# A change to a kernel

A Trainium2 kernel in Tile. Each change is traced through the code before it is run; then its result is given, and at the end why.

## The reference

~~~python
import jax, jax.numpy as jnp
from jax import lax
import numpy as np
D_MODEL = 2048
BATCH = 1
SEQ = 256
DEPTH = 2
HEAD_DIM = 128
ATTN_WIDTH = D_MODEL // 2
N_Q_HEADS = ATTN_WIDTH // HEAD_DIM
N_KV_HEADS = max(1, N_Q_HEADS // 4)
GQA_GROUP = N_Q_HEADS // N_KV_HEADS
KV_WIDTH = N_KV_HEADS * HEAD_DIM
WINDOW = 128
BLOCK = 128
GMLP_WIDTH = D_MODEL - ATTN_WIDTH
GMLP_HEAD_DIM = 128
N_GMLP_HEADS = GMLP_WIDTH // GMLP_HEAD_DIM
CHUNK = 128
IN_WIDTH = ATTN_WIDTH + 2 * KV_WIDTH + 2 * GMLP_WIDTH
D_FF = 5632
CONV_WIDTH = 3
ROPE_THETA = 10000.0
EPS = 1e-6
MASK_VALUE = -1e30
kernel_name = "hybrid_window_gqa_sgu_convffn_encoder"
def rms_norm(x, g):
    xf = x.astype(jnp.float32)
    y = xf * lax.rsqrt(jnp.mean(xf * xf, axis=-1, keepdims=True) + EPS)
    return (y * g.astype(jnp.float32)).astype(x.dtype)
def layer_norm(x, g, b):
    xf = x.astype(jnp.float32)
    mu = jnp.mean(xf, axis=-1, keepdims=True)
    xc = xf - mu
    y = xc * lax.rsqrt(jnp.mean(xc * xc, axis=-1, keepdims=True) + EPS)
    return (y * g.astype(jnp.float32) + b.astype(jnp.float32)).astype(x.dtype)
def rope_tables(seq):
    inv_freq = ROPE_THETA ** (-jnp.arange(0, HEAD_DIM, 2, dtype=jnp.float32) / HEAD_DIM)
    ang = jnp.arange(seq, dtype=jnp.float32)[:, None] * inv_freq[None, :]
    return jnp.cos(ang), jnp.sin(ang)
def apply_rope(x, cos, sin):
    xf = x.astype(jnp.float32)
    x1, x2 = jnp.split(xf, 2, axis=-1)
    c = cos[None, :, None, :]
    s = sin[None, :, None, :]
    return jnp.concatenate([x1 * c - x2 * s, x2 * c + x1 * s], axis=-1).astype(x.dtype)
def banded_window_attention(q, k, v, sink):
    B, S, _, D = q.shape
    nb = S // BLOCK
    qb = q.reshape(B, nb, BLOCK, N_KV_HEADS, GQA_GROUP, D)
    def band(t):
        tp = jnp.pad(t, ((0, 0), (BLOCK, BLOCK), (0, 0), (0, 0)))
        tp = tp.reshape(B, nb + 2, BLOCK, N_KV_HEADS, D)
        return jnp.concatenate([tp[:, :-2], tp[:, 1:-1], tp[:, 2:]], axis=2)
    kb, vb = band(k), band(v)
    s = jnp.einsum('bnqhgd,bnkhd->bnhgqk', qb, kb).astype(jnp.float32) * (D ** -0.5)
    blk = jnp.arange(nb)[:, None, None]
    q_pos = blk * BLOCK + jnp.arange(BLOCK)[None, :, None]
    k_pos = blk * BLOCK - BLOCK + jnp.arange(3 * BLOCK)[None, None, :]
    valid = (jnp.abs(k_pos - q_pos) <= WINDOW) & (k_pos >= 0) & (k_pos < S)
    s = jnp.where(valid[None, :, None, None], s, MASK_VALUE)
    sk = sink.astype(jnp.float32).reshape(N_KV_HEADS, GQA_GROUP)[None, None, :, :, None, None]
    m = jnp.maximum(jnp.max(s, axis=-1, keepdims=True), sk)
    p = jnp.exp(s - m)
    probs = p / (jnp.sum(p, axis=-1, keepdims=True) + jnp.exp(sk - m))
    out = jnp.einsum('bnhgqk,bnkhd->bnqhgd', probs.astype(v.dtype), vb)
    return out.reshape(B, S, N_Q_HEADS * D)
def chunked_spatial_gating(u, v, ln_g, ln_b, w_s, b_s):
    B, S, _ = u.shape
    nc = S // CHUNK
    vn = layer_norm(v, ln_g, ln_b).reshape(B, nc, CHUNK, N_GMLP_HEADS, GMLP_HEAD_DIM)
    f = jnp.einsum('hpq,bcqhd->bcphd', w_s, vn) + b_s.T[None, None, :, :, None]
    return u * f.reshape(B, S, GMLP_WIDTH)
def depthwise_conv_centred(h, w, b):
    S = h.shape[1]
    half = CONV_WIDTH // 2
    hp = jnp.pad(h, ((0, 0), (half, half), (0, 0)))
    out = b
    for t in range(CONV_WIDTH):
        out = out + hp[:, t:t + S] * w[t]
    return out
def conv_gated_ffn(h, w_up, conv_w, conv_b, w_down):
    a = depthwise_conv_centred(h @ w_up, conv_w, conv_b)
    g, u = jnp.split(a, 2, axis=-1)
    return (jax.nn.silu(g) * u) @ w_down
def setup_inputs(seed: int = 0) -> dict:
    key = jax.random.key(seed)
    ks = jax.random.split(key, 20)
    f32 = jnp.float32
    nrm = lambda k, shape, scale: jax.random.normal(k, shape, f32) * scale
    res_scale = (2.0 * DEPTH) ** -0.5
    return {
        "x": jax.random.normal(ks[0], (BATCH, SEQ, D_MODEL), f32),
        "norm1_g": 1.0 + nrm(ks[1], (DEPTH, D_MODEL), 0.02),
        "w_in": nrm(ks[2], (DEPTH, D_MODEL, IN_WIDTH), D_MODEL ** -0.5),
        "q_norm_g": 1.0 + nrm(ks[3], (DEPTH, HEAD_DIM), 0.02),
        "k_norm_g": 1.0 + nrm(ks[4], (DEPTH, HEAD_DIM), 0.02),
        "sink": nrm(ks[5], (DEPTH, N_Q_HEADS), 0.5),
        "sgu_ln_g": 1.0 + nrm(ks[6], (DEPTH, GMLP_WIDTH), 0.02),
        "sgu_ln_b": nrm(ks[7], (DEPTH, GMLP_WIDTH), 0.02),
        "w_s": nrm(ks[8], (DEPTH, N_GMLP_HEADS, CHUNK, CHUNK), 0.5 * CHUNK ** -0.5),
        "b_s": 1.0 + nrm(ks[9], (DEPTH, N_GMLP_HEADS, CHUNK), 0.02),
        "attn_out_g": 1.0 + nrm(ks[10], (DEPTH, ATTN_WIDTH), 0.02),
        "sgu_out_g": 1.0 + nrm(ks[11], (DEPTH, GMLP_WIDTH), 0.02),
        "w_o": nrm(ks[12], (DEPTH, D_MODEL, D_MODEL), D_MODEL ** -0.5 * res_scale),
        "norm2_g": 1.0 + nrm(ks[13], (DEPTH, D_MODEL), 0.02),
        "w_up": nrm(ks[14], (DEPTH, D_MODEL, 2 * D_FF), D_MODEL ** -0.5),
        "conv_w": nrm(ks[15], (DEPTH, CONV_WIDTH, 2 * D_FF), CONV_WIDTH ** -0.5),
        "conv_b": nrm(ks[16], (DEPTH, 2 * D_FF), 0.01),
        "w_down": nrm(ks[17], (DEPTH, D_FF, D_MODEL), D_FF ** -0.5 * res_scale),
    }
def reference(x, norm1_g, w_in, q_norm_g, k_norm_g, sink, sgu_ln_g, sgu_ln_b, w_s, b_s,
              attn_out_g, sgu_out_g, w_o, norm2_g, w_up, conv_w, conv_b, w_down):
    B, S, _ = x.shape
    cos, sin = rope_tables(S)
    splits = [ATTN_WIDTH, ATTN_WIDTH + KV_WIDTH, ATTN_WIDTH + 2 * KV_WIDTH,
              ATTN_WIDTH + 2 * KV_WIDTH + GMLP_WIDTH]
    for l in range(DEPTH):
        h = rms_norm(x, norm1_g[l])
        q, k, v, gu, gv = jnp.split(h @ w_in[l], splits, axis=-1)
        q = apply_rope(rms_norm(q.reshape(B, S, N_Q_HEADS, HEAD_DIM), q_norm_g[l]), cos, sin)
        k = apply_rope(rms_norm(k.reshape(B, S, N_KV_HEADS, HEAD_DIM), k_norm_g[l]), cos, sin)
        v = v.reshape(B, S, N_KV_HEADS, HEAD_DIM)
        attn = banded_window_attention(q, k, v, sink[l])
        sgu = chunked_spatial_gating(jax.nn.gelu(gu), jax.nn.gelu(gv),
                                     sgu_ln_g[l], sgu_ln_b[l], w_s[l], b_s[l])
        mixed = jnp.concatenate([rms_norm(attn, attn_out_g[l]), rms_norm(sgu, sgu_out_g[l])], axis=-1)
        x = x + mixed @ w_o[l]
        x = x + conv_gated_ffn(rms_norm(x, norm2_g[l]), w_up[l], conv_w[l], conv_b[l], w_down[l])
    return x
_drawn_inputs = setup_inputs
def setup_inputs(seed=0):
    import zlib
    import numpy as np
    out = dict(_drawn_inputs(seed))
    spreads = {}
    factors = {'norm1_g': 3.239,
     'q_norm_g': 8.0,
     'k_norm_g': 8.0,
     'sink': 8.0,
     'sgu_ln_g': 8.0,
     'sgu_ln_b': 8.0,
     'b_s': 7.399,
     'attn_out_g': 6.052,
     'sgu_out_g': 6.297,
     'norm2_g': 5.563,
     'conv_b': 8.0}
    for name, (base, spread) in spreads.items():
        noise = np.random.default_rng([zlib.crc32(name.encode()), seed]).standard_normal(out[name].shape)
        drawn = base * np.exp(spread * noise) if base else spread * noise
        out[name] = __import__('jax').numpy.asarray(drawn.astype(out[name].dtype))
    for name, factor in factors.items():
        out[name] = (out[name] * factor).astype(out[name].dtype)
    return out
~~~

## The kernel

This version passes the check below.

~~~python
from contextlib import ExitStack
import concourse.bass as bass
import concourse.tile as tile
from concourse import mybir
from concourse.masks import make_identity
from concourse._compat import with_exitstack
F32 = mybir.dt.float32
F32R = mybir.dt.float32r
AF = mybir.ActivationFunctionType
ALU = mybir.AluOpType
AX = mybir.AxisListType
P = 128
D = 2048
SEQ = 256
DEPTH = 2
DFF = 5632
HD = 128
NQ = 8
EPS = 1e-6
MASKED = -1e30
NK = D // P
NF = DFF // P
W = 512
KB = 4
UW = 256
UB = 8
AHEAD = 100000
WARM = 9
C_N1, C_AG, C_SG, C_N2, C_CW = 0, 16, 24, 32, 48
N_COL = 48 + 4 * 2 * NF
R_QG, R_KG, R_SINK, R_LG, R_LB, R_BS = 0, 128, 256, 264, 264 + 1024, 264 + 2048
@with_exitstack
def encoder(ctx: ExitStack, tc: tile.TileContext, xT, x, w_in, w_gu, w_o, w_up, w_down, wsT, pcol, prow, rope, out):
    nc = tc.nc
    pool = lambda name, bufs, **kw: ctx.enter_context(tc.tile_pool(name=name, bufs=bufs, **kw))
    const = pool("const", 1)
    lay = pool("lay", 2)
    slots = pool("slots", 43)
    rowp = pool("rowp", 4)
    evp = pool("evp", 4)
    rawp = pool("rawp", 3)
    hip = pool("hip", 4)
    lop = pool("lop", 4)
    scr = pool("scr", 4)
    small = pool("small", 2)
    mmp = pool("mmp", 3, space=bass.MemoryType.PSUM)
    tpp = pool("tpp", 2, space=bass.MemoryType.PSUM)
    def sl(shape, dt=F32):
        return slots.tile(shape, dt, tag="sl", name="sl")
    def row(tag):
        return rowp.tile([P, W], F32, tag=tag, name=tag)
    def ev():
        return evp.tile([P, 2, SEQ], F32, tag="ev", name="ev")
    def sc(shape):
        return scr.tile(shape, F32, tag="sc", name="sc")
    def st(shape, tag):
        return small.tile(shape, F32, tag=tag, name=tag)
    def mm():
        return mmp.tile([P, 2, W], F32, tag="mm", name="mm")
    def tp(shape):
        return tpp.tile(shape, F32, tag="tp", name="tp")
    xr = const.tile([P, 2, D], F32, tag="xr", name="xr")
    def urgent():
        return tc.high_priority(offset=AHEAD)
    def load_first(dst, src):
        tc.keep_in_program_order(nc.sync.dma_start(dst, src))
    with urgent():
        pc = lay.tile([P, N_COL], F32, tag="pc", name="pc")
        nc.scalar.dma_start(pc[:, :C_CW], pcol[0, :, :C_CW])
    ones = const.tile([P, P], F32, tag="ones", name="ones")
    with urgent():
        nc.vector.memset(ones, 1.0)
        warm = tp([P, P])
        for _ in range(WARM):
            nc.tensor.matmul(warm, ones, ones, start=True, stop=True)
        xs = [sl([P, 2, SEQ]) for _ in range(2)]
        first_raws = [rawp.tile([P, 4 * W], F32, tag="raw", name="raw") for _ in range(2)]
        for k in range(KB):
            load_first(xs[k // 2][:, k % 2, :], xT[:, k, :])
            load_first(first_raws[0][:, k * W : (k + 1) * W], w_in[0, 2, :, k * W : (k + 1) * W])
        for k in range(KB):
            load_first(first_raws[1][:, k * W : (k + 1) * W], w_in[0, 0, :, k * W : (k + 1) * W])
    mhalf = const.tile([P, 8], F32, tag="mhalf", name="mhalf")
    nc.scalar.activation(mhalf, ones[:, :8], AF.Copy, scale=-0.5)
    def lo_part(lo, part, hi):
        nc.vector.tensor_tensor(out=lo, in0=part, in1=hi.bitcast(F32), op=ALU.subtract)
    def split_weights(src, loaded=None, later=None):
        n = src.shape[-1]
        with urgent():
            raw = loaded
            if raw is None:
                raw = rawp.tile([P, 4 * W], F32, tag="raw", name="raw")
                nc.sync.dma_start(raw[:, :n], src)
            step = 2 * W if loaded is None else W
            his, los = [], []
            for h in range(0, n, 2 * W):
                hi = hip.tile([P, 2 * W], F32R, tag="hi", name="hi")
                lo = lop.tile([P, 2 * W], F32R, tag="lo", name="lo") if later is None else None
                for a in range(0, 2 * W, step):
                    part = raw[:, h + a : h + a + step]
                    cs = slice(a, a + step)
                    nc.scalar.activation(hi[:, cs], part, AF.Copy)
                    if later is None:
                        lo_part(lo[:, cs], part, hi[:, cs])
                    else:
                        later.append((part, hi[:, cs]))
                his.append(hi)
                los.append(lo)
        return his, los
    def split_later(later):
        los = []
        with urgent():
            for part, hi in later:
                lo = lop.tile([P, 2 * W], F32R, tag="lo", name="lo")
                lo_part(lo, part, hi)
                los.append(lo)
        return los
    def latest(engine=mybir.EngineType.PE):
        return next(i for i in reversed(nc.cur_bb.bb.instructions) if i.engine == engine)
    waiting = []
    def let_in():
        while waiting:
            with tc.issue_after(latest()), urgent():
                waiting.pop(0)()
    def rows_by_cols(ps, acts, src, first, last, raw=None, apart=False):
        his, los = split_weights(src, raw)
        def product(m, kk, part):
            cs = slice(kk % 2 * W, (kk % 2 + 1) * W)
            w = (his if part < 2 else los)[kk // 2][:, cs]
            nc.tensor.matmul(
                ps[m], acts[kk][:, part % 2, m * P : (m + 1) * P], w,
                start=first and kk == 0 and part == 0, stop=last and kk == KB - 1 and part == 2,
            )
        if apart:
            for m in range(2):
                for kk in range(KB):
                    for part in range(3):
                        product(m, kk, part)
            return
        for kk in range(KB):
            for m in range(2):
                product(m, kk, 0)
                product(m, kk, 1)
            for m in range(2):
                product(m, kk, 2)
            if kk == 1:
                let_in()
    def unit(acts, w):
        ps = mm()
        his, los = [], []
        for b in range(0, NK, UB):
            h, lo = split_weights(w[:, b * UW : (b + UB) * UW])
            his += h
            los += lo
        def tile_of(tiles, k, i):
            c = k % KB * UW + i * P
            return tiles[k // KB][:, c : c + P]
        for k in range(NK):
            for i in range(2):
                x1 = acts[k].rearrange("p a b -> p (a b)")
                nc.tensor.matmul(ps[:, i, :], tile_of(his, k, i), x1, start=k == 0, stop=False)
            if k == 5:
                let_in()
        for i in range(2):
            for k in range(NK):
                nc.tensor.matmul(
                    ps[:, i, :SEQ], tile_of(los, k, i), acts[k][:, 0, :], start=False, stop=k == NK - 1
                )
        return ps
    def pair(acts, ws):
        pss, his, los, later = [mm(), mm()], [], [], []
        for n, w in enumerate(ws):
            hs = []
            for b in range(0, len(acts), UB):
                h, lo = split_weights(w[:, b * UW : (b + UB) * UW], later=later if n else None)
                hs += h
                los += lo if n == 0 else []
            for k in range(len(acts)):
                for i in range(2):
                    c = k % KB * UW + i * P
                    x1 = acts[k].rearrange("p a b -> p (a b)")
                    nc.tensor.matmul(pss[n][:, i, :], hs[k // KB][:, c : c + P], x1, start=k == 0, stop=False)
        for n in range(2):
            los = split_later(later) if n else los
            for k in range(len(acts)):
                for i in range(2):
                    c = k % KB * UW + i * P
                    nc.tensor.matmul(
                        pss[n][:, i, :SEQ], los[k // KB][:, c : c + P], acts[k][:, 0, :], start=False, stop=k == len(acts) - 1
                    )
        return pss
    def joined(ps):
        with urgent():
            rest = ev()
            nc.scalar.copy(rest, ps[:, :, SEQ:])
            s = ev()
            nc.vector.tensor_tensor(out=s, in0=ps[:, :, :SEQ], in1=rest, op=ALU.add)
        return s
    def split_act(src, g):
        t = sl([P, 2, SEQ], F32R)
        nc.scalar.activation(t[:, 0, :], src, AF.Copy, scale=g)
        nc.vector.scalar_tensor_tensor(
            out=t[:, 1, :], in0=src, scalar=g, in1=t[:, 0, :].bitcast(F32), op0=ALU.mult, op1=ALU.subtract
        )
        return t
    def split_plain(src):
        t = sl([P, 2, SEQ], F32R)
        nc.scalar.activation(t[:, 0, :], src, AF.Copy)
        nc.vector.tensor_tensor(out=t[:, 1, :], in0=src, in1=t[:, 0, :].bitcast(F32), op=ALU.subtract)
        return t
    def parts(src, shape):
        hi, lo = sl(shape, F32R), sl(shape, F32R)
        nc.scalar.activation(hi, src, AF.Copy)
        nc.vector.tensor_tensor(out=lo, in0=src, in1=hi.bitcast(F32), op=ALU.subtract)
        return hi, lo
    def matmul3(out, a, b, start=True, stop=True):
        nc.tensor.matmul(out, a[0], b[0], start=start, stop=False)
        nc.tensor.matmul(out, a[0], b[1], start=False, stop=False)
        nc.tensor.matmul(out, a[1], b[0], start=False, stop=stop)
    def add_squares(acc, src, first):
        if first:
            nc.scalar.activation(acc, src, AF.Square)
        else:
            junk = sc([P, 2, SEQ])
            nc.scalar.activation(junk, src, AF.Square)
            nc.vector.tensor_tensor(out=acc, in0=acc, in1=junk, op=ALU.add)
    def inv_rms(sums, n, tag, width, r=None):
        v = st([P, width], tag + "v")
        nc.vector.tensor_scalar(v, sums, 1.0 / n, EPS, op0=ALU.mult, op1=ALU.add)
        r = st([P, width], tag + "r") if r is None else r
        nc.gpsimd.tensor_tensor(out=r, in0=v, in1=mhalf[:, :width], op=ALU.pow)
        return r
    def inv_rms_cols(acc, n, tag):
        nc.vector.tensor_tensor(out=acc[:, 0, :], in0=acc[:, 0, :], in1=acc[:, 1, :], op=ALU.add)
        got = st([P, 2], tag + "r")
        def turned():
            t = tp([P, 2, P])
            for m in range(2):
                nc.tensor.transpose(t[:, m, :], acc[:, 0, m * P : (m + 1) * P], ident)
            v = st([P, 2], tag + "s")
            nc.vector.tensor_reduce(out=v, in_=t, axis=AX.X, op=ALU.add)
            inv_rms(v, n, tag, 2, got)
        waiting.append(turned)
        return got
    def sum_squares(ssq, c):
        for m in range(2):
            junk = sc([P, W])
            nc.scalar.activation(junk, xr[:, m, c * W : (c + 1) * W], AF.Square, accum_out=ssq[:, m, c : c + 1])
    def inv_rms_rows(ssq, tag):
        v = st([P, 2], tag + "s")
        nc.vector.tensor_reduce(out=v, in_=ssq, axis=AX.X, op=ALU.add)
        return inv_rms(v, D, tag, 2)
    def as_rows(r):
        rb = lay.tile([P, SEQ], F32, tag="rb", name="rb")
        def turned():
            t = tp([P, SEQ])
            for m in range(2):
                nc.tensor.transpose(t[:, m * P : (m + 1) * P], r[:, m : m + 1].to_broadcast([P, P]), ident)
            nc.scalar.copy(rb, t)
        waiting.append(turned)
        return rb
    def layer_params(l, eng):
        pc = lay.tile([P, N_COL], F32, tag="pc", name="pc")
        eng.dma_start(pc[:, :C_CW], pcol[l, :, :C_CW])
        return pc
    def layer_params_rest(l, pc, eng):
        qk = lay.tile([P, 264], F32, tag="qk", name="qk")
        eng.dma_start(qk, prow[l : l + 1, 0:264].partition_broadcast(P))
        eng.dma_start(pc[:, C_CW:], pcol[l, :, C_CW:])
        return qk
    def rope_tables(qk, ropes):
        tabs = []
        for g0 in (R_QG, R_KG):
            t = sl([P, 2, 2, HD])
            for m in range(2):
                nc.vector.tensor_tensor(out=t[:, 0, m, :], in0=ropes[:, 0, m, :], in1=qk[:, g0 : g0 + HD], op=ALU.mult)
                for a, b in ((0, 64), (64, 0)):
                    nc.vector.tensor_tensor(
                        out=t[:, 1, m, a : a + 64],
                        in0=ropes[:, 1, m, a : a + 64],
                        in1=qk[:, g0 + b : g0 + b + 64],
                        op=ALU.mult,
                    )
            tabs.append(t)
        nsink = lay.tile([P, NQ], F32, tag="nsink", name="nsink")
        nc.vector.tensor_scalar_mul(nsink, qk[:, R_SINK : R_SINK + NQ], -1.0)
        return tabs, nsink
    def gating_tables(l):
        ws = [sl([P, 4, P]) for _ in range(2)]
        for i in range(2):
            nc.sync.dma_start(ws[i], wsT[l, :, 4 * i : 4 * i + 4, :])
        rows = []
        for r0 in (R_LG, R_LB, R_BS):
            for i in range(2):
                t = sl([P, W])
                nc.sync.dma_start(t, prow[l : l + 1, r0 + i * W : r0 + (i + 1) * W].partition_broadcast(P))
                rows.append(t)
        return ws, rows
    def rotate(rows, m, nh, tab):
        v = rows.rearrange("p (h d) -> p h d", d=HD)
        a = sl([P, nh, HD])
        nc.vector.tensor_tensor(
            out=a, in0=v, in1=tab[:, 0, m, :].unsqueeze(1).to_broadcast([P, nh, HD]), op=ALU.mult
        )
        b = sl([P, nh, HD])
        for lo, hi in ((0, 64), (64, 0)):
            nc.vector.tensor_tensor(
                out=b[:, :, lo : lo + 64],
                in0=v[:, :, hi : hi + 64],
                in1=tab[:, 1, m, lo : lo + 64].unsqueeze(1).to_broadcast([P, nh, 64]),
                op=ALU.mult,
            )
        nc.vector.tensor_tensor(out=a, in0=a, in1=b, op=ALU.add)
        return a
    def head_squares(rows, nh, ms):
        sq = sc([P, nh * HD])
        nc.scalar.activation(sq, rows, AF.Square)
        nc.vector.tensor_reduce(out=ms, in_=sq.rearrange("p (h d) -> p h d", d=HD), axis=AX.X, op=ALU.add)
    def gained(tiles, g0, pc):
        return [split_act(t[:, i, :], pc[:, g0 + 2 * j + i : g0 + 2 * j + i + 1]) for j, t in enumerate(tiles) for i in range(2)]
    def attend(g, ps, r, kT, v, tab, qk, nsink, acc, pc, outs):
        ms = st([P, 2, 4], "qms")
        rot = []
        for m in range(2):
            q = row("q")
            with urgent():
                nc.scalar.activation(q, ps[:, m, :], AF.Copy, scale=r[:, m : m + 1])
            head_squares(q, 4, ms[:, m, :])
            rot.append(rotate(q, m, 4, tab))
        qr = inv_rms(ms.rearrange("p a b -> p (a b)"), HD, "q", 8)
        qs = st([P, 8], "qs")
        nc.vector.tensor_scalar_mul(qs, qr, HD**-0.5)
        yield
        qT = []
        for h in range(0, 4, 2):
            t = tp([P, 2, SEQ])
            for i in range(2):
                for m in range(2):
                    nc.tensor.transpose(t[:, i, m * P : (m + 1) * P], rot[m][:, h + i, :], ident)
            pq = parts(t, [P, 2, SEQ])
            qT += [[v[:, i, :] for v in pq] for i in range(2)]
        yield
        nmx = st([P, 4, 2], "nmx")
        scores = []
        for h in range(4):
            t = tp([P, 2, SEQ])
            s = sl([P, 2, SEQ])
            for m in range(2):
                matmul3(t[:, m, :], [v[:, m * P : (m + 1) * P] for v in qT[h]], [v[:, g, :] for v in kT])
            for m in range(2):
                nc.vector.scalar_tensor_tensor(
                    out=s[:, m, :],
                    in0=t[:, m, :],
                    scalar=qs[:, 4 * m + h : 4 * m + h + 1],
                    in1=mask[:, m, :],
                    op0=ALU.mult,
                    op1=ALU.add,
                )
            nc.vector.tensor_reduce(out=nmx[:, h, :], in_=s, axis=AX.X, op=ALU.max, negate=True)
            scores.append(s)
        sink = qk[:, R_SINK + 4 * g : R_SINK + 4 * g + 4].unsqueeze(2).to_broadcast([P, 4, 2])
        nsk = nsink[:, 4 * g : 4 * g + 4].unsqueeze(2).to_broadcast([P, 4, 2])
        nm = st([P, 4, 2], "nm")
        nc.vector.tensor_tensor(out=nm, in0=nmx, in1=nsk, op=ALU.min)
        es = st([P, 4, 2], "es")
        nc.vector.tensor_tensor(out=es, in0=nm, in1=sink, op=ALU.add)
        rs = st([P, 4, 2], "rs")
        for h in range(4):
            for m in range(2):
                nc.scalar.activation(
                    scores[h][:, m, :], scores[h][:, m, :], AF.Exp, bias=nm[:, h, m : m + 1], accum_out=rs[:, h, m : m + 1]
                )
        nc.scalar.activation(es, es, AF.Exp)
        nc.vector.tensor_tensor(out=rs, in0=rs, in1=es, op=ALU.add)
        rec = st([P, 4, 2], "rec")
        nc.vector.reciprocal(rec, rs)
        for pr in range(2):
            yield
            for i in range(2):
                h = 2 * pr + i
                for m in range(2):
                    nc.vector.tensor_scalar_mul(scores[h][:, m, :], scores[h][:, m, :], rec[:, h, m : m + 1])
            pT = []
            for b in range(2):
                t = tp([P, 2, SEQ])
                for i in range(2):
                    for m in range(2):
                        nc.tensor.transpose(
                            t[:, i, m * P : (m + 1) * P], scores[2 * pr + i][:, m, b * P : (b + 1) * P], ident
                        )
                pT.append(parts(t.rearrange("p a b -> p (a b)"), [P, W]))
            t = tp([P, W])
            for b in range(2):
                matmul3(t, [w[:, g * HD : (g + 1) * HD] for w in v[b]], pT[b], b == 0, b == 1)
            o = sl([P, 2, SEQ])
            nc.scalar.copy(o.rearrange("p a b -> p (a b)"), t)
            add_squares(acc, o, g == 0 and pr == 0)
            outs.extend(gained([o], C_AG + 4 * g + 2 * pr, pc))
        yield
    qk = None
    ident = const.tile([P, P], F32, tag="ident", name="ident")
    make_identity(nc, ident)
    mask = const.tile([P, 2, SEQ], F32, tag="mask", name="mask")
    nc.gpsimd.memset(mask, 0.0)
    nc.gpsimd.affine_select(
        out=mask[:, 0, P:], in_=mask[:, 0, P:], compare_op=ALU.is_ge, fill=MASKED,
        base=0, pattern=[[-1, P]], channel_multiplier=1,
    )
    nc.gpsimd.affine_select(
        out=mask[:, 1, :P], in_=mask[:, 1, :P], compare_op=ALU.is_ge, fill=MASKED,
        base=0, pattern=[[1, P]], channel_multiplier=-1,
    )
    params = (pc, qk)
    hT = []
    def next_rows(c, gain, pcs):
        def turned():
            for j in (2 * c, 2 * c + 1):
                t = tp([P, 2, SEQ])
                for i in range(2):
                    for m in range(2):
                        nc.tensor.transpose(
                            t[:, i, m * P : (m + 1) * P], xr[:, m, (2 * j + i) * P : (2 * j + i + 1) * P], ident
                        )
                for i in range(2):
                    g = gain + 2 * j + i
                    hT.append(split_act(t[:, i, :], pcs[:, g : g + 1]))
        waiting.append(turned)
    def first_rows(b):
        with urgent():
            for j in (2 * b, 2 * b + 1):
                if b:
                    t = sl([P, 2, SEQ])
                    nc.sync.dma_start(t, xT[:, 2 * j : 2 * j + 2, :])
                else:
                    t = xs[j]
                for i in range(2):
                    c = C_N1 + 2 * j + i
                    hT.append(split_act(t[:, i, :], pc[:, c : c + 1]))
    def residual(ps, c, r=None):
        with urgent():
            for m in range(2):
                to = xr[:, m, c * W : (c + 1) * W]
                if r is None:
                    nc.vector.tensor_tensor(out=to, in0=ps[m], in1=to, op=ALU.add)
                else:
                    nc.vector.scalar_tensor_tensor(
                        out=to, in0=ps[m], scalar=r[:, m : m + 1], in1=to, op0=ALU.mult, op1=ALU.add
                    )
    ssq = st([P, 2, 4], "ssq")
    NB = NK // KB
    for l in range(DEPTH):
        pc, qk = params
        acts = hT
        def in_rows(ps, c, b):
            src = w_in[l, c, :, b * KB * W : (b + 1) * KB * W]
            raw = first_raws.pop(0) if l == 0 and first_raws else None
            rows_by_cols(ps, acts[b * KB : b * KB + KB], src, b == 0, b == NB - 1, raw)
        psk, psq = mm(), mm()
        for b in range(NB):
            if l == 0:
                first_rows(b)
                with tc.issue_after(latest(mybir.EngineType.Activation)):
                    if b == 1:
                        ropes = const.tile([P, 2, 2, HD], F32, tag="ropes", name="ropes")
                        nc.scalar.dma_start(ropes, rope)
                        qk = layer_params_rest(0, pc, nc.scalar)
                    if b == 2:
                        for m in range(2):
                            nc.scalar.dma_start(xr[:, m, :], x[:, m, :])
            if b == NB - 1:
                if l == 0:
                    for c in range(4):
                        sum_squares(ssq, c)
                tabs, nsink = rope_tables(qk, ropes)
                r1 = inv_rms_rows(ssq, "x")
            in_rows([psk[:, m, :] for m in range(2)], 2, b)
            if l == 0:
                in_rows([psq[:, m, :] for m in range(2)], 0, b)
        r1b = as_rows(r1)
        if l:
            for b in range(NB):
                in_rows([psq[:, m, :] for m in range(2)], 0, b)
        acca = sl([P, 2, SEQ])
        atts = []
        kms = st([P, 2, 2], "kms")
        kv = []
        for m in range(2):
            t = sl([P, W])
            with urgent():
                nc.scalar.activation(t, psk[:, m, :], AF.Copy, scale=r1[:, m : m + 1])
            head_squares(t[:, : 2 * HD], 2, kms[:, m, :])
            kv.append(t)
        rk = inv_rms(kms.rearrange("p a b -> p (a b)"), HD, "k", 4)
        krot = []
        for m in range(2):
            a = rotate(kv[m][:, : 2 * HD], m, 2, tabs[1])
            nc.vector.tensor_tensor(
                out=a, in0=a, in1=rk[:, 2 * m : 2 * m + 2].unsqueeze(2).to_broadcast([P, 2, HD]), op=ALU.mult
            )
            krot.append(a)
        vs = [parts(kv[m][:, 2 * HD :], [P, 2 * HD]) for m in range(2)]
        kT = []
        def turned_keys():
            t = tp([P, 2, SEQ])
            for h in range(2):
                for m in range(2):
                    nc.tensor.transpose(t[:, h, m * P : (m + 1) * P], krot[m][:, h, :], ident)
            kT.extend(parts(t, [P, 2, SEQ]))
        def chunk(c, steps):
            t = mm()
            ps = [t[:, m, :] for m in range(2)]
            for b in range(NB):
                in_rows(ps, c, b)
                for step in steps[b]:
                    step()
            return t
        def group_steps(g, ps):
            it = attend(g, ps, r1, kT, vs, tabs[0], qk, nsink, acca, pc, atts)
            return lambda: next(it)
        first = group_steps(0, psq)
        first()
        ps = chunk(1, [[turned_keys], [first], [], [first]] if l else [[], [], [turned_keys], [first]])
        second = group_steps(1, ps)
        second()
        ws, lrows = gating_tables(l)
        vn = []
        stats = st([P, 2, 2, 6], "bns")
        for i in range(2):
            between = [[[first], [first, second], [first], [second]], [[], [second], [], [second]]]
            if l:
                between[0] = [[first], [second], [first], [second]]
            ps = chunk(3 + i, between[i])
            for m in range(2):
                t = row("vn")
                with urgent():
                    nc.scalar.activation(t, ps[:, m, :], AF.Copy, scale=r1[:, m : m + 1])
                nc.scalar.activation(t, t, AF.Gelu_apprx_tanh)
                nc.vector.bn_stats(out=stats[:, m, i, :], in_=t)
                vn.append(t)
        mv = st([P, 2, 2], "mv")
        for m in range(2):
            nc.vector.bn_aggr(out=mv[:, m, :], in_=stats[:, m, :, :])
        var = st([P, 2], "lnv")
        nc.vector.tensor_scalar_add(var, mv[:, :, 1], EPS)
        rstd = st([P, 2], "lnr")
        nc.gpsimd.tensor_tensor(out=rstd, in0=var, in1=mhalf[:, :2], op=ALU.pow)
        r1b2 = r1b.unsqueeze(1).to_broadcast([P, 2, SEQ])
        sg, fs = [], []
        def gated(u):
            s = joined(unit(acts, w_gu[l, u]))
            with urgent():
                nc.vector.tensor_tensor(out=s, in0=s, in1=r1b2, op=ALU.mult)
                t = sl([P, 2, SEQ])
                nc.scalar.activation(t, s, AF.Gelu_apprx_tanh)
            sg.append(t)
        def spatial(u):
            i, a = u // 2, 2 * (u % 2)
            f = tp([P, 2, SEQ])
            for h in range(2):
                for m in range(2):
                    nc.tensor.matmul(
                        f[:, h, m * P : (m + 1) * P],
                        vn[2 * i + m][:, (a + h) * P : (a + h + 1) * P],
                        ws[i][:, a + h, :],
                        start=True,
                        stop=True,
                    )
            s = sl([P, 2, SEQ])
            bs = lrows[4 + i].rearrange("p (h q) -> p h q", q=P)
            for m in range(2):
                ms = slice(m * P, (m + 1) * P)
                nc.vector.tensor_tensor(out=s[:, :, ms], in0=f[:, :, ms], in1=bs[:, a : a + 2, :], op=ALU.add)
            fs.append(s)
        accs = sl([P, 2, SEQ])
        for i in range(2):
            for m in range(2):
                t = vn[2 * i + m]
                nc.vector.tensor_scalar(t, t, mv[:, m, 0:1], rstd[:, m : m + 1], op0=ALU.subtract, op1=ALU.mult)
                nc.vector.tensor_tensor(out=t, in0=t, in1=lrows[i], op=ALU.mult)
                nc.vector.tensor_tensor(out=t, in0=t, in1=lrows[2 + i], op=ALU.add)
        def gate(u):
            with urgent():
                nc.vector.tensor_tensor(out=sg[u], in0=sg[u], in1=fs[u], op=ALU.mult)
                add_squares(accs, sg[u], u == 0)
        gated(0)
        ra = inv_rms_cols(acca, D // 2, "a")
        gated(1)
        for u in range(2):
            spatial(u)
            gate(u)
        gated(2)
        for u in range(2, 4):
            spatial(u)
        gate(2)
        gated(3)
        gate(3)
        with urgent():
            gates = gained(sg, C_SG, pc)
        hT = []
        ssq = st([P, 2, 4], "ssq")
        def out_rows(half, c, r):
            t = mm()
            ps = [t[:, m, :] for m in range(2)]
            for b in range(2):
                src = w_o[l, c, :, (half * 2 + b) * KB * W : (half * 2 + b + 1) * KB * W]
                rows_by_cols(ps, (atts, gates)[half][b * KB : b * KB + KB], src, b == 0, b == 1)
            residual(ps, c, r)
        for c in range(4):
            if c == 2:
                rs = inv_rms_cols(accs, D // 2, "s")
            out_rows(0, c, ra)
        for c in range(4):
            out_rows(1, c, rs)
            next_rows(c, C_N2, pc)
            sum_squares(ssq, c)
        acts2 = hT
        r2b2 = []
        more = l + 1 < DEPTH
        if more:
            pc1 = layer_params(l + 1, nc.sync)
            params = (pc1, layer_params_rest(l + 1, pc1, nc.sync))
        def convolved(ps, ch):
            s = joined(ps)
            nc.vector.tensor_tensor(out=s, in0=s, in1=r2b2[0], op=ALU.mult)
            t = sc([P, 2, SEQ])
            for i in range(2):
                col = lambda j: pc[:, C_CW + j * 2 * NF + ch + i : C_CW + j * 2 * NF + ch + i + 1]
                nc.scalar.activation(t[:, i, :], s[:, i, :], AF.Identity, bias=col(3), scale=col(1))
                nc.vector.scalar_tensor_tensor(
                    out=t[:, i, 1:], in0=s[:, i, : SEQ - 1], scalar=col(0), in1=t[:, i, 1:], op0=ALU.mult, op1=ALU.add
                )
                nc.vector.scalar_tensor_tensor(
                    out=t[:, i, : SEQ - 1], in0=s[:, i, 1:], scalar=col(2), in1=t[:, i, : SEQ - 1], op0=ALU.mult, op1=ALU.add
                )
            return t
        for f0, f1 in ((0, 24), (24, NF)):
            ys = []
            for f in range(f0, f1, 2):
                y = sl([P, 2, SEQ])
                if f == 0:
                    ps = unit(acts2, w_up[l, f // 2])
                    r2b2.append(as_rows(inv_rms_rows(ssq, "y")).unsqueeze(1).to_broadcast([P, 2, SEQ]))
                    ps2 = unit(acts2, w_up[l, NF // 2])
                else:
                    ps, ps2 = pair(acts2, [w_up[l, f // 2], w_up[l, (NF + f) // 2]])
                nc.scalar.activation(y, convolved(ps, f), AF.Silu)
                t = convolved(ps2, NF + f)
                nc.vector.tensor_tensor(out=y, in0=y, in1=t, op=ALU.mult)
                for i in range(2):
                    ys.append(split_plain(y[:, i, :]))
            last = f1 == NF
            if last and more:
                hT = []
                ssq = st([P, 2, 4], "ssq")
            for c in range(4):
                end = last and not more and c == 3
                ps = [tp([P, W]) for _ in range(2)] if end else (lambda t: [t[:, m, :] for m in range(2)])(mm())
                for k in range(f0, f1, KB):
                    src = w_down[l, c, :, k * W : (k + KB) * W]
                    rows_by_cols(ps, ys[k - f0 : k - f0 + KB], src, k == f0, k + KB == f1, None, end and k + KB == f1)
                if not (last and not more):
                    residual(ps, c)
                    if last:
                        next_rows(c, C_N1, params[0])
                        sum_squares(ssq, c)
                    continue
                for m in range(2):
                    step = W // 2 if end and m else W
                    for a in range(0, W, step):
                        to = xr[:, m, c * W + a : c * W + a + step]
                        with urgent():
                            nc.vector.tensor_tensor(out=to, in0=ps[m][:, a : a + step], in1=to, op=ALU.add)
                        (nc.scalar if end and a else nc.sync).dma_start(out[:, m, c * W + a : c * W + a + step], to)
def kernel(x, norm1_g, w_in, q_norm_g, k_norm_g, sink, sgu_ln_g, sgu_ln_b, w_s, b_s,
           attn_out_g, sgu_out_g, w_o, norm2_g, w_up, conv_w, conv_b, w_down):
    import numpy as np
    import concourse.bacc as bacc
    from concourse.bass_utils import run_bass_kernel_spmd
    a = lambda v: np.asarray(v)
    L = DEPTH
    def blocks(w, n):
        w = w.reshape(L, -1, P, w.shape[2] // n, n).transpose(0, 3, 2, 1, 4)
        return np.ascontiguousarray(w.reshape(L, w.shape[1], P, -1))
    def cols(v):
        return a(v).reshape(L, -1, P).transpose(0, 2, 1)
    wi = a(w_in)
    NG = 3 * W
    xf = a(x).reshape(SEQ, D)
    arrays = {
        "xT": np.ascontiguousarray(xf.T.reshape(NK, P, SEQ).transpose(1, 0, 2)),
        "x": np.ascontiguousarray(xf.reshape(2, P, D).transpose(1, 0, 2)),
        "w_in": blocks(np.concatenate([wi[:, :, :NG], wi[:, :, NG + D // 2 :]], axis=2), W),
        "w_gu": blocks(wi[:, :, NG : NG + D // 2], UW),
        "w_o": blocks(a(w_o), W),
        "w_up": blocks(a(w_up), UW),
        "w_down": blocks(a(w_down), W),
        "wsT": np.ascontiguousarray(a(w_s).transpose(0, 3, 1, 2)),
        "pcol": np.ascontiguousarray(
            np.concatenate(
                [cols(norm1_g), cols(attn_out_g), cols(sgu_out_g), cols(norm2_g), cols(conv_w), cols(conv_b)], axis=2
            )
        ),
        "prow": np.ascontiguousarray(
            np.concatenate(
                [a(q_norm_g), a(k_norm_g), a(sink), a(sgu_ln_g), a(sgu_ln_b), a(b_s).reshape(L, -1)], axis=1
            )
        ),
    }
    freq = (10000.0 ** (-np.arange(0, HD, 2, dtype=np.float64) / HD)).astype(np.float32)
    ang = (np.arange(SEQ, dtype=np.float32)[:, None] * freq[None, :]).astype(np.float64)
    cos, sin = np.cos(ang).astype(np.float32), np.sin(ang).astype(np.float32)
    rope = np.stack([np.concatenate([cos, cos], 1), np.concatenate([-sin, sin], 1)])
    arrays["rope"] = np.ascontiguousarray(rope.reshape(2, 2, P, HD).transpose(2, 0, 1, 3))
    nc = bacc.Bacc("TRN2", target_bir_lowering=False, num_devices=1)
    args = [
        nc.dram_tensor(f"in_{n}", v.shape, mybir.dt.from_np(v.dtype), kind="ExternalInput").ap() for n, v in arrays.items()
    ]
    out = nc.dram_tensor("out_x", (P, 2, D), F32, kind="ExternalOutput").ap()
    with tile.TileContext(nc) as tc:
        encoder(tc, *args, out)
    r = run_bass_kernel_spmd(nc, [{f"in_{n}": v for n, v in arrays.items()}], core_ids=[0])
    return np.ascontiguousarray(np.asarray(r.results[0]["out_x"]).transpose(1, 0, 2)).reshape(x.shape)
~~~

## The check

Each version is built for the chip and then run in the instruction-level simulator with its race detector on. The run must end, and the outputs must be finite and agree with the reference within bounds. A version can fail by a data race, a semaphore race, a deadlock, NaN or inf, wrong values, a read of memory that it has not written, or a refusal by the build. The simulator fills memory that was never written with NaN and refuses most reads of bytes that still belong to an earlier tile. Tile gives a tile its slot at its first write; tiles of one tag take their slots in the order in which the code first writes them, while other ready work may be reordered; a deadlock over slots is found when the kernel is built.

## Change 1, to the kernel above

~~~diff
--- before.py
+++ after.py
@@ -348,20 +348,21 @@
             for m in range(2):
                 matmul3(t[:, m, :], [v[:, m * P : (m + 1) * P] for v in qT[h]], [v[:, g, :] for v in kT])
             for m in range(2):
-                nc.vector.scalar_tensor_tensor(
+                nc.vector.tensor_tensor_reduce(
                     out=s[:, m, :],
                     in0=t[:, m, :],
-                    scalar=qs[:, 4 * m + h : 4 * m + h + 1],
                     in1=mask[:, m, :],
-                    op0=ALU.mult,
-                    op1=ALU.add,
+                    scale=qs[:, 4 * m + h : 4 * m + h + 1],
+                    scalar=-3e38,
+                    op0=ALU.add,
+                    op1=ALU.max,
+                    accum_out=nmx[:, h, m : m + 1],
                 )
-            nc.vector.tensor_reduce(out=nmx[:, h, :], in_=s, axis=AX.X, op=ALU.max, negate=True)
             scores.append(s)
         sink = qk[:, R_SINK + 4 * g : R_SINK + 4 * g + 4].unsqueeze(2).to_broadcast([P, 4, 2])
         nsk = nsink[:, 4 * g : 4 * g + 4].unsqueeze(2).to_broadcast([P, 4, 2])
         nm = st([P, 4, 2], "nm")
-        nc.vector.tensor_tensor(out=nm, in0=nmx, in1=nsk, op=ALU.min)
+        nc.vector.scalar_tensor_tensor(out=nm, in0=nmx, scalar=-1.0, in1=nsk, op0=ALU.mult, op1=ALU.min)
         es = st([P, 4, 2], "es")
         nc.vector.tensor_tensor(out=es, in0=nm, in1=sink, op=ALU.add)
         rs = st([P, 4, 2], "rs")
~~~

### Trace

1. The diff, in order.
 - Hunk part one: in `attend`, the `scalar_tensor_tensor` per `m` becomes `tensor_tensor_reduce`. It touches `s` (tag `sl`), `t` (PSUM tag `tp`), `mask`, `qs` and now also `nmx[:, h, m : m + 1]`. `op0` goes from mult to add, `op1` from add to max, `qs` moves from `scalar` to `scale`, and `scalar=-3e38` is new.
 - Part two: the `tensor_reduce(... op=ALU.max, negate=True)` over `s` into `nmx[:, h, :]` is removed.
 - Part three: `nm = min(nmx, nsk)` becomes `scalar_tensor_tensor` with `scalar=-1.0`, `op0=ALU.mult`, `op1=ALU.min`. No pool tag or shape changes.

2. Shapes of the new instruction. `t` is `[P, 2, SEQ]`, so `t[:, m, :]` is `[128, 256]`. `s[:, m, :]` and `mask[:, m, :]` are `[128, 256]` as well. `nmx` is `[P, 4, 2]`, so `nmx[:, h, m : m + 1]` is `[128, 1]`. `qs` is `[P, 8]` and its index is `4 * m + h`: 0 for h=0, m=0; 4 for h=0, m=1; 6 for h=2, m=1; 7 for h=3, m=1. All are in range, and each operand is one element per partition or 256 per partition. Every operand is F32 and starts at a multiple of 4 bytes.

3. Memory legality. Does the instruction take two tensors from PSUM? `in0` is in PSUM and `in1=mask[:, m, :]` is in the SBUF pool `const`, so there is one PSUM input. The Trainium skill's PSUM page allows VectorE at most one tensor input from PSUM and does not count pointer scalars. The outputs `s` and `nmx` are both SBUF. All start at partition 0 and cover 128 partitions, so the two-quadrant case does not arise. This closes on the placement.

4. Is a `[P, 1]` access pattern legal as `scale`, next to an immediate `scalar`? VectorE reads `[P, 1]` operands at their own dtype, and two pointer scalars must share one. Here only one is a pointer, and it is F32. The Trainium skill does not give the operand list of this fused instruction, so whether the builder takes a pointer in `scale` is not shown by the printed lines. That stays open as a refusal risk.

5. Arithmetic of `s`. The old value is `t * qs + mask`. With `op0=ALU.add` the fused form gives `(t + mask) * qs` if the scale follows the first operation. For unmasked entries `mask` is 0.0 from `nc.gpsimd.memset(mask, 0.0)`, so `t + 0` is `t` and the product is `t * qs`, as before. If instead the scale were applied to `in0` before the add, the result would be `t * qs + mask`, the old expression exactly. Both placements give the right unmasked scores.

6. Masked entries. Under the first placement the entry is `(t - 1e30) * qs`. `qs` is `qr * HD**-0.5`, and `qr` is `(mean square + EPS) ** -0.5` from `inv_rms`. It is positive and at most 1000, so `qs` is at most about 88. The most negative product is about -8.8e31, far inside the F32 range. For q of order 3, `qs` is about 0.03 and the entry about -3e28. The later `AF.Exp` with `bias=nm` still gives 0. No sign flip is possible because `pow` with -0.5 gives a positive number. No inf arises.

7. The maximum. What does the accumulator hold after 256 elements? With `op1=ALU.max` and start value -3e38 it is `max(-3e38, s[0..255])`. -3e38 is representable in F32, whose limit is about 3.4e38. Every row has valid keys: row 0 of m=0 keeps columns 0 to 128 and row 127 of m=1 keeps all from 127. So the start value never wins. If the start value were itself multiplied by `qs`, a `qs` above about 1.13 would overflow, but the role of a start value puts it on the reduction, outside the scaled product. The Trainium skill does not say more about this instruction.

8. Could the accumulator hold the maximum of the unscaled sum? The name order puts the scale in the elementwise result and `op1` on that result. If the reduction took unscaled values, `nmx` would be too large by `1/qs`, and exponentials could underflow. The printed lines do not define this; the consistent reading is reduction of what is written to `out`. It remains a small risk of wrong values.

9. Sign. Before: `nmx` held `-max`, and `nm = min(-max, -sink)`. Now: `nmx` holds `+max`, and the second instruction computes `(nmx * -1.0) min nsk = min(-max, -sink)`. That equals the old value. A search for other readers of `nmx` finds only this line, so the missing `negate=True` has its full compensation.

10. The new `scalar_tensor_tensor`. `in0=nmx` is `[P, 4, 2]`. `nsk` is `nsink[...]` `.unsqueeze(2).to_broadcast([P, 4, 2])`, the same operand that the old `tensor_tensor` read. `nm` is `[P, 4, 2]`. An immediate -1.0 is an fp32 immediate, and both tensors are in SBUF. This closes.

11. Written before read. For h = 0, 1, 2, 3 and m = 0, 1 the fused instruction writes columns (h, m), eight in all, before `nm` reads all eight. The previous `tensor_reduce` wrote two columns per h. No column is left out, and none is written twice.

12. Ordering. An output used by the next VectorE instruction can be read stale without a wait, as the Trainium skill's VectorE page warns. Is there one? `nmx` is passed as `accum_out`, the same kind of tracked output that `sum_squares` and the `AF.Exp` lines use, and Tile generates the semaphores from the accessed tiles. The read of `t` in PSUM still follows the `matmul3` writes, and both reads of one head touch the same bank on one engine. The removed `tensor_reduce` was only a reader of `s`; the later `AF.Exp` on ScalarE still waits for the writer of `s`.

13. Slots. `nmx` has tag `nmx` with two buffers. Its first write is now the fused instruction of h=0, m=0, where it was the `tensor_reduce` of h=0, both before `nm`. `s` takes its slot at the same m=0 instruction. `t` is released after its two reads as before. Groups g=0 and g=1 of one layer overlap at most by two, and each has its own `nmx` until `nm`. No cycle is added and space is unchanged.

14. Weighing. Values, signs, ranges, coverage, memory placement and slots all agree. The open points are whether `scale` may be a pointer operand, and whether the accumulator sees the scaled result. The swapped `op0` and the `-3e38` start fit an instruction of the form `(in0 op0 in1) * scale` reduced by `op1`. The riskiest new access is `accum_out=nmx[:, h, m : m + 1]`, closed by the rewritten `nm` line that negates it after all eight writes. The forecast is a pass, with a build refusal as the main alternative.

Verdict before the run: it passes the check (chance of passing: 66 in 100).

### Result

The version passed the check.

## Why change 1 passed

A near version produced NaN or inf:

~~~text
NonfiniteError: dt.float32@sl_840_set:[[512, 128], [1, 256]]_acted has 1883 nonfinite elements, 5.7464599609375%
~~~

From that version to this one:

~~~diff
--- before.py
+++ after.py
@@ -363,5 +363,5 @@
         nsk = nsink[:, 4 * g : 4 * g + 4].unsqueeze(2).to_broadcast([P, 4, 2])
         nm = st([P, 4, 2], "nm")
-        nc.vector.tensor_tensor(out=nm, in0=nmx, in1=nsk, op=ALU.min)
+        nc.vector.scalar_tensor_tensor(out=nm, in0=nmx, scalar=-1.0, in1=nsk, op0=ALU.mult, op1=ALU.min)
         es = st([P, 4, 2], "es")
         nc.vector.tensor_tensor(out=es, in0=nm, in1=sink, op=ALU.add)
~~~

The easiest place to break is the sign of the row maximum. The removed `tensor_reduce` wrote `-max` through `negate=True`; the fused instruction leaves `+max` in `nmx`. The line `nc.vector.scalar_tensor_tensor(out=nm, in0=nmx, scalar=-1.0, in1=nsk, op0=ALU.mult, op1=ALU.min)` restores `min(-max, -sink)`, which keeps the exponent at or below zero in `AF.Exp` with `bias=nm[:, h, m : m + 1]`.

The near version differs only there: `nm` was `min(+max, -sink)`. That does not cancel a large positive score, so the exponential overflows. Its message names a float32 `sl` tile written by an activation, with row step 512 and 256 columns. This fits `scores[h][:, m, :]`, half of a `[P, 2, SEQ]` tile; the 1883 nonfinite elements, 5.75% of its 128 by 256 values, are those overflows, since the two versions differ in this line alone. The message does not name the head.

The other risks do no harm. Even if the mask is added before the scaling, masked entries stay hugely negative because `qs` is positive, and unmasked entries get `mask` equal to 0.0. Each row has valid keys, so `-3e38` never wins. All eight columns of `nmx` are written before `nm` reads them. The deciding rule, that the softmax bias must be minus the maximum, comes from the code.

The trace in hindsight. The forecast was right. Step 9 decided it, by following the sign from `negate=True` to the `-1.0`; the near version's message confirms that this line is needed. Step 12's "was only a reader of `s`" is true of the accesses to `s`; the removed `tensor_reduce` also wrote `nmx[:, h, :]`, two columns per head, as step 11 says. Recounting 88, -8.8e31, 1.13 and eight columns changes nothing. Steps 4, 7 and 8 rested on guesses about the fused instruction. The pass settles that the build takes a pointer in `scale`, and that the values stay within bounds. It does not settle whether the scale is applied before or after the mask is added, since step 5 shows both give the same unmasked scores. Chip behaviour: not run.

To carry over. When a fused reduction replaces one that had `negate=True`, follow the sign of its accumulator into every reader, up to the bias of the exponential. Check also that a mask now added before a scale meets only positive scales.
